# A change to a kernel

A Trainium2 kernel in Tile. Each change is traced through the code before it is run; then its result is given, and at the end why.

## The inputs

From the reference program:

~~~python
D_MODEL = 1024
BATCH = 1
SEQ = 2048
DEPTH = 1
GRID_W = 64
EPS = 1e-6
D_MIX = D_MODEL
NA_HEAD_DIM = 64
NA_WIDTH = D_MIX // 2
NA_HEADS = NA_WIDTH // NA_HEAD_DIM
NA_KH = 8
NA_KW = 16
DN_HEAD_DIM = 128
DN_WIDTH = D_MIX - NA_WIDTH
DN_HEADS = DN_WIDTH // DN_HEAD_DIM
DN_CONV = 5
DN_CHUNK = 64
IN_SIZES = (NA_WIDTH,) * 4 + (DN_WIDTH,) * 4 + (DN_HEADS,) * 4
D_IN = sum(IN_SIZES)
kernel_name = 'hymba_natten_gdn_encoder'
_drawn_inputs = setup_inputs
def setup_inputs(seed: int = 0) -> dict:
    key = jax.random.key(seed)
    ks = jax.random.split(key, 12)
    f32 = jnp.float32
    x = jax.random.normal(ks[0], (BATCH, SEQ, D_MODEL), f32)
    norm_w = 1.0 + 0.02 * jax.random.normal(ks[1], (DEPTH, D_MODEL), f32)
    w_in = jax.random.normal(ks[2], (DEPTH, D_MODEL, D_IN), f32) * D_MODEL ** -0.5
    qk_gain_q = 1.0 + 0.02 * jax.random.normal(ks[3], (DEPTH, NA_HEAD_DIM), f32)
    qk_gain_k = 1.0 + 0.02 * jax.random.normal(ks[4], (DEPTH, NA_HEAD_DIM), f32)
    rpb = 0.02 * jax.random.normal(ks[5], (DEPTH, NA_HEADS, 2 * NA_KH - 1, 2 * NA_KW - 1), f32)
    conv_w = jax.random.normal(ks[6], (DEPTH, DN_CONV, 3 * DN_WIDTH), f32) * DN_CONV ** -0.5
    a_log = jnp.log(jax.random.uniform(ks[7], (DEPTH, 2, DN_HEADS), f32, 1.0, 16.0))
    u = jax.random.uniform(ks[8], (DEPTH, 2, DN_HEADS), f32)
    dt = jnp.exp(u * (jnp.log(0.1) - jnp.log(0.001)) + jnp.log(0.001))
    dt_bias = dt + jnp.log(-jnp.expm1(-dt))
    dn_norm_w = 1.0 + 0.02 * jax.random.normal(ks[9], (DEPTH, DN_HEAD_DIM), f32)
    w_out = jax.random.normal(ks[10], (DEPTH, D_MIX, D_MODEL), f32) * D_MIX ** -0.5
    return {'x': x, 'norm_w': norm_w, 'w_in': w_in, 'qk_gain_q': qk_gain_q, 'qk_gain_k': qk_gain_k,
            'rpb': rpb, 'conv_w': conv_w, 'a_log': a_log, 'dt_bias': dt_bias,
            'dn_norm_w': dn_norm_w, 'w_out': w_out}
def setup_inputs(seed=0):
    import zlib
    import numpy as np
    out = dict(_drawn_inputs(seed))
    spreads = {}
    factors = {'norm_w': 4.299, 'qk_gain_q': 8.0, 'qk_gain_k': 8.0, 'rpb': 121.18, 'dn_norm_w': 20.246}
    for name, (base, spread) in spreads.items():
        noise = np.random.default_rng([zlib.crc32(name.encode()), seed]).standard_normal(out[name].shape)
        drawn = base * np.exp(spread * noise) if base else spread * noise
        out[name] = __import__('jax').numpy.asarray(drawn.astype(out[name].dtype))
    for name, factor in factors.items():
        out[name] = (out[name] * factor).astype(out[name].dtype)
    return out
~~~

## The kernel

This version passes the check below. Parts that the changes do not touch are left out, as marked.

~~~python
import numpy as np
from contextlib import ExitStack
import concourse.bass as bass
import concourse.tile as tile
from concourse import mybir
from concourse.masks import make_identity
F32 = mybir.dt.float32
F32R = mybir.dt.float32r
I32 = mybir.dt.int32
AF = mybir.ActivationFunctionType
ALU = mybir.AluOpType
AX = mybir.AxisListType
PSUM = bass.MemoryType.PSUM
DRAM = bass.MemoryType.DRAM
EPS = 1e-6
SB = 4
LB = 3
NA_S0, NA_S1 = 6, 7
PP = 2
HIA = ('t1',)
NA_D = (0, 1, 2, 3)
TG = (("q", 256), ("q", 256), ("k", 256), ("k", 256), ("v", 256), ("v", 256), ("z", 256), ("z", 256), ("dz", 264), ("g", 264))
TOFF = [sum(n for _, n in TG[:i]) for i in range(len(TG))]
NA_R0 = (0, 4, 12, 20)
NA_NR = (12, 16, 16, 12)
NA_C0 = (0, 8, 24, 40)
NA_NC = (24, 32, 32, 24)
NA_T0 = (0, 24, 24, 56)
NA_TY = (0, 1, 1, 2)
NA_TR = (4, 0, 0)
NA_TM = ((0, 12), (12, 16), (28, 12))
def rsqrt_newton(nc, pool, out, x, tag):
    sh = list(x.shape)
    t = pool.tile(sh, F32, tag=tag + "t", name=tag + "t")
    y = pool.tile(sh, F32, tag=tag + "y", name=tag + "y")
    nc.vector.tensor_scalar(y.bitcast(I32), x.bitcast(I32), 1, None, op0=ALU.logical_shift_right)
    nc.vector.tensor_scalar(y.bitcast(I32), y.bitcast(I32), -1.0, float(0x5F3759DF), op0=ALU.mult, op1=ALU.add)
    for i in range(3):
        nc.vector.tensor_tensor(out=t, in0=y, in1=y, op=ALU.mult)
        nc.vector.scalar_tensor_tensor(t, in0=t, scalar=-0.5, in1=x, op0=ALU.mult, op1=ALU.mult)
        nc.vector.scalar_tensor_tensor(out if i == 2 else y, in0=t, scalar=1.5, in1=y, op0=ALU.add, op1=ALU.mult)
def natural(d):
    return d.rearrange("(g r cg c) n -> g r c cg n", g=4, r=8, cg=4)
class Trunk:
    def __init__(self, tc, io):
        self.tc, self.nc, self.io = tc, tc.nc, io
        self.V, self.A, self.G, self.PE = tc.nc.vector, tc.nc.scalar, tc.nc.gpsimd, tc.nc.tensor
        self.dma, self.put = tc.nc.sync.dma_start, tc.nc.scalar.dma_start
    def pool(self, st, name, bufs, **k):
        k.setdefault("reuse_waits", "tile")
        if k.get("space") is DRAM:
            k.pop("reuse_waits")
        return st.enter_context(self.tc.tile_pool(name=name, bufs=bufs, **k))
    def open_projection(self, st):
        io, dma, V = self.io, self.dma, self.V
        P = lambda *a, **k: self.pool(st, *a, **k)
        self.xp, self.wp, self.ld, self.tp, self.sm = P("p1x", 1), P("p1w", 8), P("p1ld", 2), P("p1t", 2), P("p1s", 2)
        self.acc = P("p1acc", 6 - PP, space=PSUM)
        self.trp = P("p1tr", 2, space=PSUM)
        xp = self.xp
        self.nw = xp.tile([128, 8], F32, name="nw")
        dma(self.nw, io["norm_w"])
        self.gq = xp.tile([128, 2], F32, name="gqk")
        dma(self.gq, io["gains"])
        V.scalar_tensor_tensor(self.gq[:, 0:1], in0=self.gq[:, 0:1], scalar=0.125, in1=self.gq[:, 1:2], op0=ALU.mult, op1=ALU.mult)
        self.dnw = xp.tile([128, 512], F32, name="dnw")
        dma(self.dnw, io["dn_norm"].broadcast_to([128, 512]))
        self.rstd = xp.tile([128, 16], F32, name="rstd")
        self.xss = xp.tile([128, 16], F32, name="xss")
    def open_conv(self, st):
        self.cc = self.pool(st, "p1cc", 1)
        self.cp = self.pool(st, "p1c", 2)
        self.cw = self.cc.tile([128, 12, 5], F32, name="cw")
        self.dma(self.cw, self.io["conv_w"])
        self.tailC = self.cc.tile([128, 12, 4], F32, name="tailC")
        self.tailO = self.cc.tile([128, 12, 126], F32, name="tailO")
    def piece(self, src, j, N, name):
        r = self.ld.tile([128, 2, 264], F32, tag="wr", bufs=4, name=f"wr_{name}{j}")[:, :, :N]
        h = self.wp.tile([128, 2, 264], F32R, tag="wh", name=f"wh_{name}{j}")[:, :, :N]
        l = self.wp.tile([128, 2, 264], F32R, tag="wl", name=f"wl_{name}{j}")[:, :, :N]
        self.dma(r, src[:, 2 * j : 2 * j + 2, :])
        if name[:2] in HIA:
            self.A.activation(h, r, AF.Copy)
        else:
            self.V.tensor_copy(h, r)
        self.G.tensor_tensor(out=l, in0=r, in1=h.bitcast(F32), op=ALU.subtract)
        return [h[:, 0], h[:, 1]], [l[:, 0], l[:, 1]]
    def weights(self, src, N, name):
        wh, wl = [], []
        for j in range(4):
            h, l = self.piece(src, j, N, name)
            wh += h
            wl += l
        return wh, wl
    def load_x(self, half, src, N):
        self.xh, self.xl, wh, wl = [], [], [], []
        for k in range(8):
            if k % 2 == 0:
                h, l = self.piece(src, k // 2, N, f"c{half}0")
                wh += h
                wl += l
            r = self.xpool.tile([128, 1024], F32, tag="xr", name=f"xr{half}_{k}")
            self.dma(r, self.io["xt"][half, :, k, :])
            h = self.xp.tile([128, 1024], F32R, tag=f"xh{k}", name=f"xh{half}{k}")
            l = self.xp.tile([128, 1024], F32R, tag=f"xl{k}", name=f"xl{half}{k}")
            self.A.activation(h, r, AF.Copy, scale=self.nw[:, k : k + 1])
            self.V.scalar_tensor_tensor(l, in0=r, scalar=self.nw[:, k : k + 1], in1=h.bitcast(F32), op0=ALU.mult, op1=ALU.subtract)
            self.xh.append(h)
            self.xl.append(l)
        return wh, wl
    def token_norms(self):
        rstd, xss = self.rstd, self.xss
        self.rrow = []
        for half in range(2):
            hs = slice(half * 8, half * 8 + 8)
            for t in range(half * 8, half * 8 + 8):
                r = self.xpool.tile([128, 1024], F32, tag="xr", name=f"xt{t}")
                self.dma(r, self.io["xq"][t])
                self.A.activation(r, r, AF.Square, accum_out=xss[:, t : t + 1])
            self.V.tensor_scalar(xss[:, hs], xss[:, hs], 1.0 / 1024, EPS, op0=ALU.mult, op1=ALU.add)
            rsqrt_newton(self.nc, self.sm, rstd[:, hs], xss[:, hs], "rs")
            pr = self.trp.tile([128, 512], F32, tag="tr", name=f"prs{half}")
            self.PE.transpose(pr[:8, :128], rstd[:, hs], self.ident)
            rsT = self.sm.tile([8, 128], F32, tag="rsT", bufs=1, name=f"rsT{half}")
            self.V.tensor_copy(rsT, pr[:8, :128])
            rd = self.dram.tile([8, 128], F32, name=f"rstd_d{half}")
            self.put(rd, rsT)
            self.rrow.append(rd)
    def token_row(self, half):
        r = self.cc.tile([128, 2, 4, 128], F32, tag="rrow", name=f"rrow{half}")
        self.put(r.rearrange("p a b c -> p (a b c)"), self.rrow[half].rearrange("(o a) b -> o (a b)", o=1).broadcast_to([128, 1024]))
        return r
    def conv_half(self, half, grps=range(6)):
        PE, V, A, G, dma = self.PE, self.V, self.A, self.G, self.dma
        base = 2 if half == 0 else 4
        c0, nch = (0, 7) if half == 0 else (7, 9)
        n = 1022 if half == 0 else 1026
        for grp in grps:
# ... lines 139 to 148 left out
            def mm(ct, g, k):
                pt = accs[ct, g]
                cs, gs = slice(ct * 128, ct * 128 + 128), slice(g * 512, g * 512 + 512)
                PE.matmul(pt, wh[k][:, cs], xh[k][:, gs], start=(k == 0), stop=False)
                PE.matmul(pt, wh[k][:, cs], xl[k][:, gs], start=False, stop=False)
                PE.matmul(pt, wl[k][:, cs], xh[k][:, gs], start=False, stop=(k == 7))
            new = lambda ct, g: self.acc.tile([128, 512], F32, tag="acc", name=f"pc{half}{grp}{ct}{g}")
# ... lines 156 to 163 left out
            for ct in range(2):
                tl = grp * 2 + ct
                kind, head = tl // 4, tl % 4
                cb = self.cp.tile([128, 1030], F32, tag="cb", name=f"cb{half}{tl}")
# ... lines 168 to 188 left out
                ca = self.cp.tile([128, 1026], F32, tag="ca", bufs=1, name=f"ca{half}{tl}")[:, :n]
# ... lines 190 to 192 left out
                co = self.cp.tile([128, 1152], F32, tag="co", name=f"co{half}{tl}")
# ... lines 194 to 199 left out
                if kind < 2:
                    self.put(self.kq_d[:, head, kind, c0 * 128 : (c0 + nch) * 128], co[:, : nch * 128])
                for c1 in range(0, nch, 4):
                    m = min(4, nch - c1)
                    cc = c0 + c1
                    pt = self.trp.tile([128, 4, 128], F32, tag="tr", name=f"ptr{half}{tl}{c1}")
                    for c in range(m):
                        PE.transpose(pt[:, c, :], co[:, (c1 + c) * 128 : (c1 + c + 1) * 128], self.ident)
                    if kind < 2:
                        ss = self.ssk if kind == 0 else self.ssq
                        jk = self.sm.tile([128, 128], F32, tag="junk", bufs=1, name=f"jk{half}{tl}{c1}")
# ... lines 211 to 214 left out
                    to = self.cp.tile([128, 4, 128], F32, tag="tok", name=f"to{half}{tl}{c1}")
# ... lines 216 to 220 left out
            if grp in (1, 3):
                src = self.ssk if grp == 1 else self.ssq
                cs = slice(c0, c0 + nch)
                e = self.sm.tile([128, 4, 9], F32, tag="e", bufs=1, name=f"e{half}{grp}")[:, :, :nch]
                r = self.sm.tile([128, 4, 9], F32, tag="er", bufs=1, name=f"er{half}{grp}")[:, :, :nch]
# ... lines 226 to 232 left out
    def token_group(self, half, t):
# ... lines 234 to 238 left out
        for g in range(2):
            gg = half * 2 + g
            big = self.tp.tile([128, 4, N], F32, tag="big", bufs=3, name=f"tb{half}{t}{g}")
            if kind in "qk":
                sq = self.tp.tile([128, 4, N], F32, tag="big", bufs=3, name=f"sq{half}{t}{g}")
            for cg in range(4):
                ts_ = slice((g * 4 + cg) * 128, (g * 4 + cg + 1) * 128)
                pt = self.acc.tile([128, 512], F32, tag="acc", name=f"pt{half}{t}{g}{cg}")[:, :N]
# ... lines 247 to 272 left out
                        self.put(natural(self.g_d)[gg][:, :, cg], big[:, cg, 248:264])
            else:
                ssn = self.sm.tile([128, 16], F32, tag="ssn", name=f"ssn{half}{t}{g}")
                cc = self.sm.tile([128, 16], F32, tag="cc", name=f"cc{half}{t}{g}")
                h16 = lambda a: a.rearrange("p a (h n) -> p (a h) n", n=64)
                V.tensor_reduce(out=ssn, in_=h16(sq), axis=AX.X, op=ALU.add)
                V.tensor_scalar(ssn, ssn, 1.0 / 64, EPS, op0=ALU.mult, op1=ALU.add)
                rsqrt_newton(self.nc, self.sm, cc, ssn, "qk")
                G.tensor_tensor(out=h16(big), in0=h16(big), in1=cc.unsqueeze(2).to_broadcast([128, 16, 64]), op=ALU.mult)
                w = 0 if kind == "q" else 1
                for pr in range(2):
                    pt = self.trp.tile([128, 4, 128], F32, tag="tr", name=f"pq{half}{t}{g}{pr}")
                    for cg in range(4):
                        PE.transpose(pt[:, cg, :], big[:, cg, pr * 128 : (pr + 1) * 128], self.ident)
                    hi = self.tp.tile([128, 512], F32R, tag="qhi", name=f"qhi{half}{t}{g}{pr}")
                    lo = self.tp.tile([128, 512], F32R, tag="qlo", name=f"qlo{half}{t}{g}{pr}")
                    if kind == "q":
                        s = pt.rearrange("p a b -> p (a b)")
                        A.activation(hi, s, AF.Copy, scale=self.gq[:, 0:1])
                        V.scalar_tensor_tensor(lo, in0=s, scalar=self.gq[:, 0:1], in1=hi.bitcast(F32), op0=ALU.mult, op1=ALU.subtract)
                    else:
                        s = pt.rearrange("p cg (r c) -> p r cg c", r=8)
                        oh, ol = (a.rearrange("p (r cg c) -> p r cg c", r=8, cg=4) for a in (hi, lo))
                        A.activation(oh, s, AF.Copy)
                        V.tensor_tensor(out=ol, in0=s, in1=oh.bitcast(F32), op=ALU.subtract)
                    rows = slice((t % 2) * 256 + pr * 128, (t % 2) * 256 + pr * 128 + 128)
                    cols = slice(gg * 512, gg * 512 + 512)
                    self.put(self.qk_d[w, 0, rows, cols], hi.bitcast(F32))
                    self.put(self.qk_d[w, 1, rows, cols], lo.bitcast(F32))
    def gate_tables(self, c0, c1):
        V, A, dma, PE, io = self.V, self.A, self.dma, self.PE, self.io
        C = c1 - c0
        W = C * 8
        us = slice(c0 * 8, c1 * 8)
        with ExitStack() as st:
            gp = self.pool(st, f"gp{c0}", 1, side="right")
            N = lambda n: f"{n}{c0}"
            raw = gp.tile([128, C, 2, 2, 4], F32, name=N("graw"))
            dma(raw.rearrange("p c d t h -> p c (d t h)"), self.g_d[c0 * 128 : c1 * 128].rearrange("(c p) n -> p c n", p=128))
            gc = gp.tile([128, 2, 8], F32, name=N("gcon"))
            dma(gc.rearrange("p a b -> p (a b)"), io["gate_c"].broadcast_to([128, 16]))
            tri = gp.tile([128, 4, 128], F32, name=N("tri"))
            dma(tri, io["tri"])
            T = lambda n: gp.tile([128, C, 2, 4], F32, name=N(n))
            flat = lambda t: t.rearrange("p c d h -> p (c d h)")
            al = gp.tile([128, 8], F32, name=N("al"))
            A.activation(al, gc[:, 0], AF.Exp)
            V.tensor_scalar(al, al, -1.0, None, op0=ALU.mult)
            a = T("ga")
            per = lambda t: t.rearrange("p (d h) -> p d h", d=2).unsqueeze(1).to_broadcast([128, C, 2, 4])
            V.tensor_tensor(out=a, in0=raw[:, :, :, 1, :], in1=per(gc[:, 1]), op=ALU.add)
            e, s, s2, p = T("ge"), T("gs"), T("gs2"), T("gpoly")
            V.scalar_tensor_tensor(flat(e), in0=flat(a), scalar=-1.0, in1=flat(a), op0=ALU.mult, op1=ALU.max)
            A.activation(flat(e), flat(e), AF.Exp, scale=-1.0)
            V.tensor_scalar(flat(s), flat(e), 2.0, None, op0=ALU.add)
            V.reciprocal(flat(s), flat(s))
            V.tensor_tensor(out=flat(s), in0=flat(s), in1=flat(e), op=ALU.mult)
            V.tensor_tensor(out=flat(s2), in0=flat(s), in1=flat(s), op=ALU.mult)
            V.tensor_scalar(flat(p), flat(s2), 2.0 / 17, 2.0 / 15, op0=ALU.mult, op1=ALU.add)
            for n in (13, 11, 9, 7, 5, 3, 1):
                V.tensor_tensor(out=flat(p), in0=flat(p), in1=flat(s2), op=ALU.mult)
                V.tensor_scalar(flat(p), flat(p), 2.0 / n, None, op0=ALU.add)
            V.tensor_tensor(out=flat(p), in0=flat(p), in1=flat(s), op=ALU.mult)
            V.scalar_tensor_tensor(flat(a), in0=flat(a), scalar=0.0, in1=flat(p), op0=ALU.max, op1=ALU.add)
            V.tensor_tensor(out=a, in0=a, in1=per(al), op=ALU.mult)
            b = T("gb")
            A.activation(b, raw[:, :, :, 0, :], AF.Exp, scale=-1.0)
            V.tensor_scalar(flat(b), flat(b), 1.0, None, op0=ALU.add)
            V.reciprocal(flat(b), flat(b))
            q4 = lambda t: t.rearrange("p (c d h) -> p c d h", c=C, d=2)
            cst, Gt, dec, eK = (t[:, us] for t in (self.cst, self.Gt, self.dec, self.eK))
            for d in range(2):
                V.scalar_tensor_tensor(q4(cst)[:, :, d], in0=b[:, :, d], scalar=-1.0, in1=self.rk2[:, :, c0:c1].rearrange("p h c -> p c h"), op0=ALU.mult, op1=ALU.mult)
            pg = self.pp.tile([128, 4, 128], F32, tag="pp", name=N("pg"))[:, :, :W]
            for i in range(4):
                PE.matmul(pg[:, i], tri[:, i], flat(a), start=True, stop=True)
            gs4 = gp.tile([128, 4, W], F32, name=N("gs4"))
            V.tensor_copy(gs4, pg)
            lg = self.eG[:, us]
            lk = gp.tile([128, W], F32, name=N("lk"))
            for d in range(2):
                g_ = q4(gs4[:, d])[:, :, d]
                V.tensor_copy(q4(Gt)[:, :, d], g_)
                V.tensor_tensor(out=q4(lg)[:, :, d], in0=g_, in1=q4(gs4[:, 2 + d])[:, :, d], op=ALU.add)
                V.tensor_tensor(out=q4(lk)[:, :, d], in0=q4(gs4[:, 3 - d])[:, :, d], in1=g_, op=ALU.subtract)
            V.tensor_tensor(out=dec, in0=gs4[:, 2], in1=gs4[:, 3], op=ALU.add)
            A.activation(dec, dec, AF.Exp)
            A.activation(lg, lg, AF.Exp)
            A.activation(lk, lk, AF.Exp)
            V.tensor_tensor(out=eK, in0=lk, in1=cst, op=ALU.mult)
            pt = self.pp.tile([128, 128], F32, tag="pp", name=N("pgt"))
            PE.transpose(pt[:W], Gt, self.ident)
            row = gp.tile([128, 128], F32, name=N("grow"))
            V.tensor_copy(row[:W], pt[:W])
            self.put(self.gt_d[us], row[:W])
    def chunk(self, c):
        V, A, G, dma, cp = self.V, self.A, self.G, self.dma, self.pc
        kq = cp.tile([128, 4, 2, 128], F32, tag="kq", bufs=self.pcb, name=f"pkq{c}")
        dma(kq, self.kq_d[:, :, :, c * 128 : c * 128 + 128])
        gb = cp.tile([128, 8, 128], F32, tag="gb", bufs=self.pcb, name=f"pgb{c}")
        dma(gb.rearrange("p a b -> p (a b)"), self.gt_d.rearrange("(c u) n -> c (u n)", u=8)[c : c + 1].broadcast_to([128, 1024]))
        V.tensor_tensor(out=gb, in0=gb, in1=self.Gt[:, c * 8 : c * 8 + 8].unsqueeze(2).to_broadcast([128, 8, 128]), op=ALU.subtract)
        G.affine_select(gb[:, 0:4], gb[:, 0:4], pattern=[[0, 4], [1, 128]], compare_op=ALU.is_ge, fill=-1e30, base=0, channel_multiplier=-1)
        G.affine_select(gb[:, 4:8], gb[:, 4:8], pattern=[[0, 4], [-1, 128]], compare_op=ALU.is_ge, fill=-1e30, base=0, channel_multiplier=1)
        A.activation(gb, gb, AF.Exp)
        ai = [cp.tile([128, 2, 4, 128], F32, tag="ai", name=f"ai{c}{d}") for d in range(2)]
        for h2 in range(2):
            pt = self.pp.tile([128, 2, 256], F32, tag="pp", name=f"pk{c}{h2}")
            for j in range(2):
                h = h2 * 2 + j
                self.PE.matmul(pt[:, j], kq[:, h, 0], kq[:, h].rearrange("p a b -> p (a b)"), start=True, stop=True)
            for j in range(2):
                h = h2 * 2 + j
                for d in range(2):
                    u = c * 8 + d * 4 + h
                    V.scalar_tensor_tensor(ai[d][:, :, h], in0=pt[:, j].rearrange("p (a b) -> p a b", a=2), scalar=self.cst[:, u : u + 1],
                                           in1=gb[:, d * 4 + h].unsqueeze(1).to_broadcast([128, 2, 128]), op0=ALU.mult, op1=ALU.mult)
        for d in range(2):
            self.put(self.ad_d[d, :, c], ai[d][:, 0])
            self.put(self.it_d[d, :, c], ai[d][:, 1])
    def solve(self, c0, c1, k):
        with ExitStack() as st:
            pu = self.pool(st, f"pu{c0}", 1, side="right")
            for d in range(2):
                self.blocks(d, c0, c1, pu, (self.V, self.V) if d == 0 else (self.G, self.V))
        with ExitStack() as st:
            self.pj = self.pool(st, f"pj{c0}", 1, side="right")
            self.jb = 1 if c0 == 0 else 2
            self.wn = [[self.pj.tile([128, 4 * k, 128], F32, name=f"wn{c0}{d}{i}") for i in range(self.jb)] for d in range(2)]
            self.wt = [[self.pj.tile([128, 4 * k, 64], F32, name=f"wt{c0}{d}{i}") for i in range(self.jb)] for d in range(2)]
            for d in range(2):
                for t in self.wn[d] + self.wt[d]:
                    self.G.memset(t, 0.0)
            for i in range(c0, c1, k):
                for d in range(2):
                    a = i if d == 0 else max(c0, c1 + c0 - i - k)
                    self.join(d, a, min(i + k, c1) if d == 0 else c1 + c0 - i)
    def blocks(self, d, c0, c1, pool, eng):
        dma, n = self.dma, 4 * (c1 - c0)
        S = 1 if 4 * n <= 128 else 2
        P = 4 * n // S
        U = pool.tile([P, S, 32, 32], F32, name=f"U{c0}{d}")
        X = pool.tile([P, 1024], F32, name=f"X{c0}{d}")
        place = lambda t, b: t[b // S * n : b // S * n + n, b % S]
        for b in range(4):
            r = slice(32 * b, 32 * b + 32)
            dma(place(U, b), self.ad_d[d, r, c0:c1, :, r].rearrange("j c h i -> (c h) j i"))
        for m in range(30, 0, -1) if d == 0 else range(1, 31):
            js, is_ = (slice(0, m), slice(m + 1, 32)) if d == 0 else (slice(m + 1, 32), slice(0, m))
            nj, ni = js.stop - js.start, is_.stop - is_.start
            for e, o in ((eng[0], slice(0, S)),) if eng[0] is eng[-1] or S == 1 else ((eng[0], slice(0, 1)), (eng[1], slice(1, 2))):
                k = o.stop - o.start
                x = X[:, 512 * o.start :][:, : k * nj * ni].rearrange("p (s a b) -> p s a b", s=k, a=nj)
                e.tensor_tensor(out=x, in0=U[:, o, js, m : m + 1].to_broadcast([P, k, nj, ni]), in1=U[:, o, m : m + 1, is_].to_broadcast([P, k, nj, ni]), op=ALU.mult)
                e.tensor_tensor(out=U[:, o, js, is_], in0=U[:, o, js, is_], in1=x, op=ALU.add)
        self.V.memset(U.rearrange("p s j i -> p s (j i)")[:, :, 0 : 32 * 32 : 33], 1.0)
        T = X.rearrange("p (i j) -> p i j", i=32)
        skip = 3 if d == 0 else 0
        for s in range(S):
            self.V.tensor_copy(T, U[:, s].rearrange("p j i -> p i j"))
            for b in range(s, 4, S):
                if b != skip:
                    self.dma(self.ut_d[d, 32 * b : 32 * b + 32, c0:c1].rearrange("i c h j -> (c h) i j"), T[b // S * n : b // S * n + n])
        for b in range(4):
            self.dma(self.wd_d[d, 32 * b : 32 * b + 32, c0:c1].rearrange("j c h i -> (c h) j i"), place(U, b))
    def join(self, d, c, c1):
        dma, A, PE = self.dma, self.A, self.PE
        n = 4 * (c1 - c)
        W, T = self.wn[d][0][:, :n], self.wt[d][0][:, :n]
        for t in self.wn[d], self.wt[d]:
            t.append(t.pop(0))
        E = self.pj.tile([128, n, 128], F32, tag="e", bufs=self.jb, name=f"e{d}{c}")
        dma(E.rearrange("p (c h) i -> p c h i", h=4), self.ad_d[d, :, c:c1])
        skip = 3 if d == 0 else 0
        r = [slice(32 * b, 32 * b + 32) for b in range(4)]
        for b in range(4):
            dma(W[r[b], :, r[b]], self.wd_d[d, r[b], c:c1].rearrange("j c h i -> j (c h) i"))
            if b != skip:
                dma(T[r[b], :, r[b % 2]], self.ut_d[d, r[b], c:c1].rearrange("j c h i -> j (c h) i"))
        f, s = (0, 1) if d == 0 else (1, 0)
        y1 = self.pj.tile([128, n, 32], F32, tag="y1", name=f"y1{d}{c}")
        new = lambda m, w: self.pp.tile([128, n, w], F32, tag="pp", name=f"p{m}{d}{c}")
        fs = [(2 * b + f, 2 * b + s) for b in range(2)]
        p = new("a", 32)
        for u in range(n):
            for i, o in fs:
                PE.matmul(p[r[o], u], E[r[i], u, r[o]], T[r[i], u, r[i % 2]], start=True, stop=True)
        for i, o in fs:
            A.activation(y1[r[o]], p[r[o]], AF.Copy)
        p = new("b", 32)
        for u in range(n):
            for i, o in fs:
                PE.matmul(p[r[i], u], y1[r[o], u], W[r[o], u, r[o]], start=True, stop=True)
            i, o = fs[f]
            PE.matmul(p[r[o], u], W[r[o], u, r[o]], y1[r[o], u], start=True, stop=True)
        for i, o in fs:
            A.activation(W[r[i], :, r[o]], p[r[i]], AF.Copy)
        i, o = fs[f]
        A.activation(T[r[o], :, r[i % 2]], p[r[o]], AF.Copy)
        y2 = self.pj.tile([128, n, 64], F32, tag="y2", name=f"y2{d}{c}")
        F, S = slice(64 * f, 64 * f + 64), slice(64 * s, 64 * s + 64)
        p = new("c", 64)
        for u in range(n):
            PE.matmul(p[S, u], E[F, u, S], T[F, u], start=True, stop=True)
        A.activation(y2[S], p[S], AF.Copy)
        p = new("d", 64)
        for u in range(n):
            PE.matmul(p[F, u], y2[S, u], W[S, u, S], start=True, stop=True)
        A.activation(W[F, :, S], p[F], AF.Copy)
        dma(self.w_d[d, :, c:c1], W.rearrange("p (c h) i -> p c h i", h=4))
    def open_windows(self, st):
        self.nh = self.pool(st, "nh", 1, side="right")
        self.qa, self.ql, self.k = {}, {}, {}
    def load_queries(self, h, x):
        j, cs, rows = h % 2, slice(1024 * x, 1024 * x + 1024), slice(64 * h, 64 * h + 64)
        if j == 0:
            self.ql[x] = self.nh.tile([128, 1024], F32R, tag=f"ql{x}", name=f"ql{h}{x}")
            self.dma(self.ql[x].bitcast(F32), self.qk_d[0, 1, 64 * h : 64 * h + 128, cs])
        self.qa[x] = self.nh.tile([128, 1024], F32R, tag=f"q{x}", name=f"q{h}{x}")
        self.dma(self.qa[x].bitcast(F32), self.qk_d[0, 0:1, rows, cs].to_broadcast([2, 64, 1024]))
    def load_keys(self, h):
        j, rows = h % 2, slice(64 * h, 64 * h + 64)
        own, other = slice(64 * j, 64 * j + 64), slice(64 - 64 * j, 128 - 64 * j)
        k = self.nh.tile([128, 2048], F32R, tag="k", bufs=2, name=f"k{h}")
        self.dma(k[own].bitcast(F32), self.qk_d[1, 0, rows])
        self.dma(k[other].bitcast(F32), self.qk_d[1, 1, rows])
        self.k[h] = k.rearrange("p (r c) -> p r c", c=64)
    def open_attention(self, st):
        P = lambda *a, **k: self.pool(st, *a, **k)
        self.nt, self.nv, self.ns, nm = P("nt", 1), P("nv", 2), P("ns", 2), P("nm", 1)
        self.psc, self.ppt, self.ppo = P("psc", 2, space=PSUM), P("ppt", 2, space=PSUM), P("ppo", 1, space=PSUM)
        self.mask = self.nt.tile([128, 40], F32, name="namask")
        self.dma(self.mask, self.io["na_mask"])
        self.om = [nm.tile([128, 4, 128], F32, name=f"na_o{g}") for g in range(4)]
        self.z, self.tabs, self.vs = {}, {}, {}
    def load_values(self, h):
        vg = self.v_d.rearrange("(b r c) n -> r c b n", b=8, r=4)
        for cg in range(4):
            n = NA_NC[cg]
            v = self.nv.tile([128, 8, 128], F32, tag=f"v{cg}", name=f"v{h}{cg}")
            for r in range(4):
                self.dma(v[r * n : r * n + n], vg[r, NA_C0[cg] : NA_C0[cg] + n, :, h * 64 : h * 64 + 128])
            self.vs[h // 2, cg] = v
    def load_bias(self, h):
        self.raw = self.nt.tile([128, 16, 80], F32, tag="raw", name=f"rpb{h}")
        self.dma(self.raw, self.io["rpb"][h])
    def bias_table(self, h, ty):
        m0, mr = NA_TM[ty]
        t = self.tabs[ty] = self.nt.tile([128, mr, 80], F32, tag=f"tab{ty}", name=f"tab{h}{ty}")
        eng = self.V if h == 0 else self.G
        eng.tensor_tensor(out=t, in0=self.raw[:, NA_TR[ty] : NA_TR[ty] + mr], in1=self.mask[:, m0 : m0 + mr].unsqueeze(2).to_broadcast([128, mr, 80]), op=ALU.add)
    def feed(self, h, g):
        if g == 0:
            if h == 0:
                self.load_bias(0)
                self.bias_table(0, 0)
                self.bias_table(0, 1)
                self.load_values(0)
            else:
                self.load_queries(h, 1)
            self.bias_table(h, 2)
        elif g == 1 and h % 2 == 1 and h < 7:
            self.load_values(h + 1)
        elif g == 2 and h < 7:
            self.load_queries(h + 1, 0)
            self.load_keys(h + 1)
            self.load_bias(h + 1)
        elif g == 3 and h < 7:
            self.bias_table(h + 1, 0)
            self.bias_table(h + 1, 1)
    def chain(self, key, ins):
        i = ins.ins
        prev = self.chains.get(key)
        if prev is not None:
            self.tc.add_manual_dep(i, prev, mybir.DependencyInfo(mybir.DependencyClass.NoSync, mybir.DependencyReason.DATA), reason="order")
        self.chains[key] = i.name
    def attend(self, between):
        units = [(h, g, pair) for h in range(8) for g in range(4) for pair in range(2)]
        self.chains, self.u = {}, {}
        for i in range(len(units) + NA_D[-1]):
            for m in range(2):
                for st, d in zip((self.scores, self.probs), NA_D):
                    if 0 <= i - d < len(units):
                        st(*units[i - d], m)
            for st, d in zip((self.values, self.gate), NA_D[2:]):
                if 0 <= i - d < len(units):
                    st(*units[i - d])
            between(i)
    def scores(self, h, g, pair, m):
        V, A, PE = self.V, self.A, self.PE
        j = h % 2
        own = slice(64 * j, 64 * j + 64)
        if (pair, m) == (0, 0):
            if g == 0:
                self.kh = self.k.pop(h)
            if j == 0:
                self.z[g] = self.ns.tile([128, 4, 128], F32, tag=f"z{g}", bufs=1, name=f"z{h}{g}")
                self.dma(self.z[g], self.z_d[g * 4 : g * 4 + 4, :, h * 64 : h * 64 + 128].rearrange("q p n -> p q n"))
            self.feed(h, g)
            mn = self.ns.tile([128, 4], F32, tag="mn", bufs=4, name=f"mn{h}{g}")
            sm = self.ns.tile([128, 4], F32, tag="sm", bufs=4, name=f"sm{h}{g}")
            self.u[h, g] = dict(mn=mn, sm=sm, z=self.z[g][:, :, 64 * j : 64 * j + 64], s={}, pts={})
        u = self.u[h, g]
        nr, r0 = NA_NR[g], NA_R0[g]
        cg = 2 * pair + m
        ncl, c0, t0 = NA_NC[cg], NA_C0[cg], NA_T0[cg]
        x, q0 = g // 2, ((g * 4 + cg) % 8) * 128
        N, qs = nr * ncl, slice(q0, q0 + 128)
        ps = self.psc.tile([128, 512], F32, tag="sc", name=f"sc{h}{g}{cg}")[:, :N]
        win = self.kh[:, r0 : r0 + nr, c0 : c0 + ncl]
        self.chain("PE", PE.matmul(ps, self.qa[x][:, qs], win, start=True, stop=False))
        self.chain("PE", PE.matmul(ps, self.ql[x][own, qs], win[own], start=False, stop=True))
        s = self.ns.tile([128, 512], F32, tag="s", bufs=SB, name=f"s{h}{g}{cg}")[:, :N]
        v3 = lambda t: t.rearrange("p (r c) -> p r c", c=ncl)
        self.chain("V", V.tensor_tensor_reduce(out=v3(s), in0=v3(ps), in1=self.tabs[NA_TY[g]][:, :, t0 : t0 + ncl], scale=-1.0, scalar=1e30, op0=ALU.add, op1=ALU.min, accum_out=u["mn"][:, cg : cg + 1]))
        self.chain("A", A.activation(s, s, AF.Exp, bias=u["mn"][:, cg : cg + 1], scale=-1.0, accum_out=u["sm"][:, cg : cg + 1]))
        u["s"][cg] = s
    def probs(self, h, g, pair, m):
        u = self.u[h, g]
        nb, cg = NA_NR[g] // 4, 2 * pair + m
        M = 4 * NA_NC[cg]
        pt = self.ppt.tile([128, 4, 128], F32, tag="pt", name=f"pt{h}{g}{cg}")
        for b in range(nb):
            self.chain("PE", self.PE.transpose(pt[:M, b], u["s"][cg][:, b * M : b * M + M], self.ident))
        t = self.ns.tile([128, 4, 128], F32, tag="pts", bufs=4, name=f"pts{h}{g}{cg}")
        self.chain("A", self.A.activation(t[:M, :nb], pt[:M, :nb], AF.Copy))
        u["pts"][cg] = t
    def values(self, h, g, pair):
        u = self.u[h, g]
        nb, b0 = NA_NR[g] // 4, NA_R0[g] // 4
        if pair == 0:
            u["po"] = self.ppo.tile([128, 2, 128], F32, tag="po", name=f"po{h}{g}")
        for b in range(nb):
            for m in range(2):
                cg = 2 * pair + m
                M = 4 * NA_NC[cg]
                self.chain("PE", self.PE.matmul(u["po"][64 * m : 64 * m + 64, pair], self.vs[h // 2, cg][:M, b0 + b, 64 * (h % 2) : 64 * (h % 2) + 64], u["pts"][cg][:M, b], start=(b == 0), stop=(b == nb - 1)))
        if pair == 1:
            u["ot"] = self.ns.tile([128, 2, 128], F32, tag="ot", name=f"ot{h}{g}")
            self.chain("A", self.A.activation(u["ot"], u["po"], AF.Copy))
    def gate(self, h, g, pair):
        if pair == 0:
            return
        V, u, j = self.V, self.u.pop((h, g)), h % 2
        pr = self.ppt.tile([128, 4, 128], F32, tag="pt", name=f"pr{h}{g}")[:, :2]
        for i in range(2):
            self.chain("PE", self.PE.transpose(pr[:, i], u["ot"][:, i], self.ident))
        pr = pr.rearrange("p a (b n) -> p (a b) n", n=64)
        sm = u["sm"]
        V.reciprocal(sm, sm)
        for cg in range(4):
            self.chain("V", V.scalar_tensor_tensor(self.om[g][:, cg, j * 64 : j * 64 + 64], in0=pr[:, cg], scalar=sm[:, cg : cg + 1], in1=u["z"][:, cg], op0=ALU.mult, op1=ALU.mult))
        if j == 1:
            self.dma(self.na_d[g * 4 : g * 4 + 4, :, (h - 1) * 64 : (h + 1) * 64].rearrange("q p n -> p q n"), self.om[g])
    def open_recurrence(self, st):
        P = lambda *a, **k: self.pool(st, *a, **k)
        self.lp, self.op, self.sp, self.rf = P("rl", LB), P("ro", 16), P("rs", 2), P("rf", 2)
        self.pr = P("rpr", 2, space=PSUM)
        self.po_, self.ptag = self.pr, "r"
        self.Sst = [self.sp.tile([128, 4, 128], F32, tag=f"S{d}", name=f"S{d}i") for d in range(2)]
        for t in self.Sst:
            self.G.memset(t, 0.0)
        self.oacc = {}
    def open_output(self, st):
        P = lambda *a, **k: self.pool(st, *a, **k)
        self.wo, self.fp = P("rwo", 1), P("rf2", 2)
        self.po_, self.ptag = P("rpo", 2, space=PSUM), "o"
        self.pt_, self.py_ = P("rpt", 1, space=PSUM), P("rpy", 3, space=PSUM)
    def load_wout(self):
        self.woh, self.wol = [], []
        for k in range(8):
            r = self.fp.tile([128, 1024], F32, tag="x", name=f"wo{k}")
            self.dma(r, self.io["w_out"][:, k])
            h = self.wo.tile([128, 1024], F32R, name=f"woh{k}")
            l = self.wo.tile([128, 1024], F32R, name=f"wol{k}")
            self.A.activation(h, r, AF.Copy)
            self.G.tensor_tensor(out=l, in0=r, in1=h.bitcast(F32), op=ALU.subtract)
            self.woh.append(h)
            self.wol.append(l)
    def step(self, d, c, first):
# ... lines 653 to 655 left out
        w = lp.tile([128, 4, 128], F32, tag="w", name="w" + n)
        dma(w, self.w_d[d, :, c])
        it = lp.tile([128, 4, 128], F32, tag="it", name="it" + n)
        dma(it, self.it_d[d, :, c])
        kq = lp.tile([128, 4, 2, 128], F32, tag="kq", name="kq" + n)
        dma(kq, self.kq_d[:, :, :, c * 128 : c * 128 + 128])
        kv = lp.tile([128, 2, 4, 128], F32, tag="kv", name="kv" + n)
# ... lines 663 to 667 left out
        pk = self.pr.tile([128, 4, 128], F32, tag="r", name="pk" + n)
        for h in range(4):
            PE.matmul(pk[:, h], kq[:, h, 0], s0[:, h], start=True, stop=True)
        f = self.rf.tile([128, 4, 128], F32, tag="f", name="f" + n)
        for h in range(4):
            V.scalar_tensor_tensor(f[:, h], in0=pk[:, h], scalar=self.eG[:, u0 + h : u0 + h + 1], in1=vt[:, h], op0=ALU.mult, op1=ALU.subtract)
        pz = self.pr.tile([128, 4, 128], F32, tag="r", name="pz" + n)
        for h in range(4):
            PE.matmul(pz[:, h], w[:, h], f[:, h], start=True, stop=True)
        z = self.rf.tile([128, 4, 128], F32, tag="z", name="z" + n)
        A.activation(z, pz, AF.Copy)
        if not last:
            pS = self.pr.tile([128, 4, 128], F32, tag="r", name="pS" + n)
            for h in range(4):
                PE.matmul(pS[:, h], kt[:, h], z[:, h], start=True, stop=True)
            s1 = self.sp.tile([128, 4, 128], F32, tag=f"S{d}", name="S" + n)
# ... lines 684 to 686 left out
        pq = self.po_.tile([128, 4, 128], F32, tag=self.ptag, name="pq" + n)
        pi = self.po_.tile([128, 4, 128], F32, tag=self.ptag, name="pi" + n)
# ... lines 689 to 692 left out
        if first:
            o = self.oacc[c] = self.op.tile([128, 4, 128], F32, tag="oacc", name=f"oacc{c}")
        else:
            o = self.fp.tile([128, 4, 128], F32, tag="oq", name="oq" + n)
# ... lines 697 to 701 left out
    def from_tiles(self, t, d, c):
        g, r = c // 4, (c % 4) * 2
        for j in range(2):
            self.dma(t[64 * j : 64 * j + 64].rearrange("p a b -> p (a b)"), d[g * 4 : g * 4 + 4, (r + j) * 16 : (r + j + 1) * 16, :])
    def finish(self, c):
# ... lines 707 to 709 left out
        sq = fp.tile([128, 4, 128], F32, tag="sq", bufs=1, name=f"sq{c}")
        A.activation(sq, o, AF.Square)
        ss = fp.tile([128, 4], F32, tag="ss", name=f"ss{c}")
# ... lines 713 to 717 left out
        co = fp.tile([128, 4], F32, tag="co", name=f"co{c}")
        rsqrt_newton(self.nc, fp, co, ss, "fn")
        V.tensor_tensor(out=co, in0=co, in1=rq, op=ALU.mult)
        dz = fp.tile([128, 4, 128], F32, tag="dz", name=f"dz{c}")
        self.from_tiles(dz, self.dz_d, c)
        na = fp.tile([128, 4, 128], F32, tag="na", name=f"na{c}")
        self.from_tiles(na, self.na_d, c)
        x = fp.tile([128, 1024], F32, tag="x", name=f"x{c}")
# ... lines 726 to 728 left out
        hi = fp.tile([128, 8, 128], F32R, tag="chi", name=f"chi{c}")
        lo = fp.tile([128, 8, 128], F32R, tag="clo", name=f"clo{c}")
        for j, t in enumerate((na, o)):
            pt = self.pt_.tile([128, 4, 128], F32, tag="t", name=f"ct{c}{j}")
# ... lines 733 to 737 left out
        for n in range(2):
            ns = slice(n * 512, n * 512 + 512)
            py = self.py_.tile([128, 512], F32, tag="y", name=f"py{c}{n}")
# ... lines 741 to 746 left out
    def run(self):
        with ExitStack() as st:
            cst = self.pool(st, "const", 1)
            self.dram = self.pool(st, "dram", 1, space=DRAM)
            self.ident = cst.tile([128, 128], F32, name="ident")
            make_identity(self.nc, self.ident)
            for n in ("ssk", "ssq", "rkinv", "rk2", "rq"):
                setattr(self, n, cst.tile([128, 4, 16], F32, name=n))
            for n in ("cst", "Gt", "dec", "eK", "eG"):
                setattr(self, n, cst.tile([128, 128], F32, name=n))
            D = lambda n, sh: setattr(self, n, self.dram.tile(sh, F32, name=n))
# ... lines 758 to 815 left out
                def between(i):
                    if i in at:
                        s = at[i]
                        self.step(0, s, True)
                        self.step(1, 15 - s, True)
# ... lines 821 to 830 left out
def trunk(tc, io):
    Trunk(tc, io).run()
def host_inputs(x, norm_w, w_in, qk_gain_q, qk_gain_k, rpb, conv_w, a_log, dt_bias, dn_norm_w, w_out):
# ... lines 834 to 841 left out
    W = w_in[0].reshape(8, 128, 4112).transpose(1, 0, 2)
    d["wc"] = np.stack([W[:, :, o : o + 256] for p in (2560, 2048, 3072) for o in (p, p + 256)])
    order = np.concatenate([np.arange(0, 2048), np.arange(3584, 4112)])
    d["wt"] = np.concatenate([W[:, :, order[o : o + n]].reshape(128, 8 * n) for o, (_, n) in zip(TOFF, TG)], axis=1)
    d["conv_w"] = conv_w[0].reshape(5, 3, 4, 128)[:, [1, 0, 2]].transpose(3, 1, 2, 0).reshape(128, 12, 5)
    d["gains"] = np.stack([np.tile(qk_gain_q[0], 2), np.tile(qk_gain_k[0], 2)], axis=1)
    d["dn_norm"] = np.tile(dn_norm_w[0], 4).reshape(1, 512)
# ... lines 849 to 873 left out
def kernel(**inputs):
    import concourse.bacc as bacc
    from concourse.bass_utils import run_bass_kernel_spmd
    arrays = host_inputs(**inputs)
    nc = bacc.Bacc("TRN2", target_bir_lowering=False, num_devices=1)
    io = {n: nc.dram_tensor(f"in_{n}", a.shape, mybir.dt.from_np(a.dtype), kind="ExternalInput").ap() for n, a in arrays.items()}
    io["out"] = nc.dram_tensor("out_y", (2048, 1024), F32, kind="ExternalOutput").ap()
    with tile.TileContext(nc, schedule_with_timeline_sim=True) as tc:
        trunk(tc, io)
    r = run_bass_kernel_spmd(nc, [{f"in_{n}": a for n, a in arrays.items()}], core_ids=[0])
    return r.results[0]["out_y"].reshape(1, 2048, 1024)
~~~

## The check

Each version is built for the chip and then run in the instruction-level simulator with its race detector on. The run must end, and the outputs must be finite and agree with the reference within bounds. A version can fail by a data race, a semaphore race, a deadlock, NaN or inf, wrong values, a read of memory that it has not written, or a refusal by the build. The simulator fills memory that was never written with NaN and refuses most reads of bytes that still belong to an earlier tile. Tile gives a tile its slot at its first write; tiles of one tag take their slots in the order in which the code first writes them, while other ready work may be reordered; a deadlock over slots is found when the kernel is built.

## Change 1, to the kernel above

~~~diff
--- before.py
+++ after.py
@@ -404,9 +404,9 @@
                 for t in self.wn[d] + self.wt[d]:
                     self.G.memset(t, 0.0)
             for i in range(c0, c1, k):
-                for d in range(2):
-                    a = i if d == 0 else max(c0, c1 + c0 - i - k)
-                    self.join(d, a, min(i + k, c1) if d == 0 else c1 + c0 - i)
+                both = self.join(0, i, min(i + k, c1)), self.join(1, max(c0, c1 + c0 - i - k), c1 + c0 - i)
+                for _ in zip(*both):
+                    pass
     def blocks(self, d, c0, c1, pool, eng):
         dma, n = self.dma, 4 * (c1 - c0)
         S = 1 if 4 * n <= 128 else 2
@@ -450,7 +450,8 @@
             if b != skip:
                 dma(T[r[b], :, r[b % 2]], self.ut_d[d, r[b], c:c1].rearrange("j c h i -> j (c h) i"))
         f, s = (0, 1) if d == 0 else (1, 0)
-        y1 = self.pj.tile([128, n, 32], F32, tag="y1", name=f"y1{d}{c}")
+        yield
+        y1 = self.pj.tile([128, n, 32], F32, tag="y1", bufs=2, name=f"y1{d}{c}")
         new = lambda m, w: self.pp.tile([128, n, w], F32, tag="pp", name=f"p{m}{d}{c}")
         fs = [(2 * b + f, 2 * b + s) for b in range(2)]
         p = new("a", 32)
@@ -459,6 +460,7 @@
                 PE.matmul(p[r[o], u], E[r[i], u, r[o]], T[r[i], u, r[i % 2]], start=True, stop=True)
         for i, o in fs:
             A.activation(y1[r[o]], p[r[o]], AF.Copy)
+        yield
         p = new("b", 32)
         for u in range(n):
             for i, o in fs:
@@ -469,17 +471,20 @@
             A.activation(W[r[i], :, r[o]], p[r[i]], AF.Copy)
         i, o = fs[f]
         A.activation(T[r[o], :, r[i % 2]], p[r[o]], AF.Copy)
-        y2 = self.pj.tile([128, n, 64], F32, tag="y2", name=f"y2{d}{c}")
+        y2 = self.pj.tile([128, n, 64], F32, tag="y2", bufs=2, name=f"y2{d}{c}")
         F, S = slice(64 * f, 64 * f + 64), slice(64 * s, 64 * s + 64)
+        yield
         p = new("c", 64)
         for u in range(n):
             PE.matmul(p[S, u], E[F, u, S], T[F, u], start=True, stop=True)
         A.activation(y2[S], p[S], AF.Copy)
+        yield
         p = new("d", 64)
         for u in range(n):
             PE.matmul(p[F, u], y2[S, u], W[S, u, S], start=True, stop=True)
         A.activation(W[F, :, S], p[F], AF.Copy)
         dma(self.w_d[d, :, c:c1], W.rearrange("p (c h) i -> p c h i", h=4))
+        yield
     def open_windows(self, st):
         self.nh = self.pool(st, "nh", 1, side="right")
         self.qa, self.ql, self.k = {}, {}, {}
~~~

### Trace

1. The diff, hunk by hunk.
- `solve`: the loop that called `self.join(d, ...)` for d = 0 and then d = 1 now makes two generators and advances them alternately with `for _ in zip(*both)`. Ranges of c and c1 are as before.
- `join`, first yield: placed after the loads of E, W and T. Tag `y1` in pool `pj` goes from the pool's 1 buffer to 2.
- `join`, second yield: after product "a" and its copies into y1.
- `join`, third yield: after product "b" and its copies. Tag `y2` goes to 2 buffers.
- `join`, fourth yield: after product "c". A fifth follows the store to `w_d`.
- Unchanged but crossed by the new order: tag `e` with `bufs=self.jb`, tag `pp` in PSUM, and `wn`/`wt`.

2. Does every statement of both generators run? Each has five yields. `zip` advances generator 0, then generator 1, in each round.
- Round 1 runs the loads of both, round 2 both "a", round 3 both "b", round 4 both "c", round 5 both "d" and the stores.
- In round 6 generator 0 stops and `zip` ends without resuming generator 1, which already stands after its final store because of the trailing `yield`.
- No work is lost. The arguments are also equal: with i = c0, d = 1 gets `max(c0, c1 + c0 - i - k)` = max(c0, c1 - k) and the end c1, as before.

3. Do the locals survive suspension? `W`, `T`, `E`, `f`, `s`, `r`, `fs`, `y1`, `y2`, `F`, `S` are generator locals, one set per direction. `p` is overwritten within a generator only after its copies have been traced. `self.wn[d]` is rotated in round 1, after `W` and `T` have been taken, and the lists are separate for each d. No name crosses directions.

4. Does sharing y1 and y2 hold? In round 2 y1 of d = 0 and y1 of d = 1 are both written, and they are read in round 3. Two live tiles, two buffers. y2 is written in round 4 and read in round 5, again two live tiles and two buffers. The next trip's y1 of d = 0 waits for product "b" of the earlier trip, which precedes it in the code. These two tags fit.

5. PSUM tag `pp`. Product "a" of d = 0 is written by its matmuls and read by `A.activation(y1[r[o]], p[r[o]], AF.Copy)` before the yield, so no `pp` tile of `join` is held across a yield. The buffer count is in the lines left out of `run`, but even one buffer would serve. The code order of first writes in this tag is now a0, a1, b0, b1, c0, c1, d0, d1, where the digit is the direction. Before the change it was a0, b0, c0, d0, a1, b1, c1, d1.

6. Tag `e`. The tile is `E = self.pj.tile([128, n, 128], F32, tag="e", bufs=self.jb, ...)`, and `self.jb = 1 if c0 == 0 else 2`. First write: `dma(E.rearrange(...), self.ad_d[d, :, c:c1])`, in round 1. Reads: product "a", `E[r[i], u, r[o]]`, in round 2, and product "c", `PE.matmul(p[S, u], E[F, u, S], T[F, u], ...)`, in round 4. Live tiles from round 1 to round 4: E0 and E1. With c0 = 0 there is one slot.

7. Is c0 = 0 ever used? The call to `solve` is among the lines left out. Yet `step` reads `self.w_d[d, :, c]`, and `join` writes `w_d` only for chunks inside the c0..c1 given to `solve`. Chunk 0 lies in such a range only if c0 is 0. `between` runs `step(0, s)` and `step(1, 15 - s)` over the chunks, and the branch on `c0 == 0` exists for this call. So the one-slot case is reached.

8. Is the one slot merely a delay? Trace the first trip with c0 = 0.
- Round 1, d = 0: the load of E0 takes the only `e` slot.
- Round 1, d = 1: the load of E1 needs that slot. It is freed once all accessors of E0 are done, the last being the matmuls c0.
- a0 can run, with its copies into y1. The next first write of `pp` in code order is a1, whose matmuls read E1 and so wait for E1's load.
- c0 writes a `pp` tile whose first write comes after those of a1, b0 and b1. Tiles of one tag are first written in code order, so c0 may not pass a1.
- Cycle: E1's load waits for the release of E0; that release waits for c0; c0 stands behind a1 in tag `pp`; a1 waits for E1.

9. Can reordering break the cycle? Work that is ready may move, for example the loads of W and T for d = 1, which use their own tiles. Neither b0 nor c0 may, since each first-writes a `pp` tile after a1. More `pp` buffers would not help, because the order of first writes rather than the count blocks c0. In the old code, E1's load came in the code after every read of E0, so the single slot only serialised the two directions.

10. Calls with c0 above 0: jb = 2, so E0 and E1 hold separate slots. The second trip's E0 waits for the first trip's c0, which precedes it in every order. `wn` and `wt` have two tiles per direction there. No cycle arises in that case.

11. Space. Product "c" has `[128, n, 64]` fp32, and by the Trainium skill's PSUM page a single matmul output keeps within a 2 KiB bank; if the tile fits in one bank, n is at most 8. Extra y1 is then at most 8·32·4 = 1024 bytes and extra y2 at most 8·64·4 = 2048 bytes per partition, 3 KiB together. The other pools open beside `pj` are set in left-out lines, so a total cannot be formed.

12. Data hazards and operands. No operand changes engine, memory or shape. T is read by product "c" after the "b" copies of the same direction, as before. The scratch in DRAM is read and written per d, so directions do not overlap. Tile adds the waits between engines.

13. Weighing. The `e` cycle needs only the first trip of the call with c0 = 0 and holds on every schedule that keeps first writes of a tag in order. It would be found when the kernel is built. A space refusal is possible but cannot be shown. The forecast is a deadlock over the single `e` slot against the order of `pp`.

Verdict before the run: it deadlocks (chance of passing: 4 in 100).

### Result

The version deadlocked.

~~~text
DeadlockException: Deadlock detected!
Tile e15_2197 (needed by I-2198, InstDMACopy from kernel.py::445) is waiting for a slot of tag 'e' of pool 'pj0' (bufs=1); all of that tag's slots are held by e00_2188.
Tile kq114_11457 (needed by I-11458, InstDMACopy from kernel.py::666) is waiting for a slot of tag 'kq' of pool 'rl' (bufs=3); all of that tag's slots are held by kq00_11004, kq01_11405, kq115_11056.
Tile kv114_11459 (needed by I-11460, InstDMACopy from kernel.py::668) is waiting for a slot of tag 'kv' of pool 'rl' (bufs=3); all of that tag's slots are held by kv00_11006, kv01_11407, kv115_11058.
Tile rpb2_11317 (needed by I-11318, InstDMACopy from kernel.py::523) is waiting for a slot of tag 'raw' of pool 'nt' (bufs=1); all of that tag's slots are held by rpb1_10866.
Tile tab10_10951 (needed by I-10952, InstTensorTensor from kernel.py::528) is waiting for a slot of tag 'tab0' of pool 'nt' (bufs=1); all of that tag's slots are held by tab00_10726.
Tile tab11_10953 (needed by I-10954, InstTensorTensor from kernel.py::528) is waiting for a slot of tag 'tab1' of pool 'nt' (bufs=1); all of that tag's slots are held by tab01_10728.
Tile tab12_11140 (needed by I-11141, InstTensorTensor from kernel.py::528) is waiting for a slot of tag 'tab2' of pool 'nt' (bufs=1); all of that tag's slots are held by tab02_10750.
If the tiles on a line above must be live at the same time, raise bufs= for their tag or give some of them another tag.
  line 886, in kernel: with tile.TileContext(nc, schedule_with_timeline_sim=True) as tc:
~~~

## Trying a fix

Step 8 found it: e15 is E of direction 1, waiting for pj0's single slot held by e00; the rl and nt lines likely follow from that stall. The repair must release E after product "a"; a short-lived reload serves "c" without enlarging pj0.

~~~diff
--- before.py
+++ after.py
@@ -442,6 +442,4 @@
         for t in self.wn[d], self.wt[d]:
             t.append(t.pop(0))
-        E = self.pj.tile([128, n, 128], F32, tag="e", bufs=self.jb, name=f"e{d}{c}")
-        dma(E.rearrange("p (c h) i -> p c h i", h=4), self.ad_d[d, :, c:c1])
         skip = 3 if d == 0 else 0
         r = [slice(32 * b, 32 * b + 32) for b in range(4)]
@@ -452,4 +450,6 @@
         f, s = (0, 1) if d == 0 else (1, 0)
         yield
+        E = self.pj.tile([128, n, 128], F32, tag="e", bufs=self.jb, name=f"e{d}{c}")
+        dma(E.rearrange("p (c h) i -> p c h i", h=4), self.ad_d[d, :, c:c1])
         y1 = self.pj.tile([128, n, 32], F32, tag="y1", bufs=2, name=f"y1{d}{c}")
         new = lambda m, w: self.pp.tile([128, n, w], F32, tag="pp", name=f"p{m}{d}{c}")
@@ -475,4 +475,6 @@
         F, S = slice(64 * f, 64 * f + 64), slice(64 * s, 64 * s + 64)
         yield
+        E = self.pj.tile([128, n, 128], F32, tag="e", bufs=self.jb, name=f"ec{d}{c}")
+        dma(E[F].rearrange("p (c h) i -> p c h i", h=4), self.ad_d[d, F, c:c1])
         p = new("c", 64)
         for u in range(n):
~~~

Each E is now loaded and read between two yields, so every wait for its slot points to earlier code, even with one slot. Product "c" reads only partitions F, which its reload fills from ad_d. Tag e keeps its size, so the patch adds no SBUF. The extra DMAs shift the schedule, and a space refusal or other fault from the larger y1 and y2 may have been hidden; both seem unlikely. Chance of passing: 88 in 100.

The patched version passed the check.

The run confirms that the build now orders the code and the outputs pass, though the patched version was not run on a chip. The patch cures the fault for the check and keeps the two directions interleaved. It gives up the early load of `E` in round 1 and loads part of `ad_d` a second time. Moving that first load past the yield was not tested alone, nor was a second `e` slot. By the code, that move alone leaves the cycle, since `E` of direction 0 would still be held until its product "c". The word "must" in the plan is too strong: as step 10 shows for the calls with two slots, a second `e` slot also breaks the cycle, if the space allows it.

## Why change 1 failed

The rule that decides the case is the check's own: tiles of one tag are first written in code order. With one `e` slot, a wait can be met only if the accessors that free the slot do not themselves stand behind the waiting load. The order `for d in range(2)` protected these lines before: direction 0 passed its last read, `E[F, u, S]`, before direction 1 loaded. The part that `pp` plays is likely, since the message names only `e`.

On a chip. The build stops while the instructions are being ordered, so no program exists and nothing reaches a chip.

The trace in hindsight. The forecast of a deadlock was right, by the right cause. Steps 6, 8 and 9 decided it and hold.

Step 7 inferred the call with c0 = 0, since the call is in left-out lines; `pj0` and `e00` confirm it. The name `e15` shows direction 1 starting at chunk 5. Step 5 left the `pp` count open, and step 9 rightly made the order of first writes decisive whatever that count is.

Step 11's doubt about space is settled for the patched version: it keeps `bufs=2` for `y1` and `y2` in every call, c0 = 0 included, with the size of `e` unchanged, and it passed. A second `e` slot for c0 = 0 was not tried.

To carry over. When two sequential calls are interleaved, check every tag whose tile lives across the new switch points, not only the tags whose `bufs` was raised, and use the smallest value a variable buffer count takes.
